# A change to a kernel

A Trainium2 kernel in raw Bass. Each change is traced through the code before it is run; then its result is given, and at the end why.

## The inputs

From the reference program:

~~~python
D_MODEL = 1024
BATCH = 1
SEQ = 512
DEPTH = 2
DEC_BATCH = 8
DEC_SEQ = 4
PAST_LEN = 2048
PAGE_SIZE = 128
HEAD_DIM = 64
N_Q_HEADS = 12
N_KV_HEADS = 4
GQA_GROUP = N_Q_HEADS // N_KV_HEADS
WINDOW = 128
Q_BLOCK = WINDOW
ROPE_THETA = 10000.0
CONV_CH = N_Q_HEADS * HEAD_DIM
CONV_W = 3
N_MEM = 256
N_X_HEADS = 4
X_DIM = N_X_HEADS * HEAD_DIM
D_FF = 4 * D_MODEL
N_MIXERS = 2
N_ATT_LAYERS = (DEPTH + 1) // 2
N_CONV_LAYERS = DEPTH // 2
ATT_IN = N_Q_HEADS * HEAD_DIM + 2 * N_KV_HEADS * HEAD_DIM + X_DIM
CONV_IN = 3 * CONV_CH + X_DIM
MIX_OUT = CONV_CH + X_DIM
EPS = 1e-6
NEG = -1e30
kernel_name = "hybrid_swa_sink_shortconv_memxattn_step"
_drawn_inputs = setup_inputs
def setup_inputs(seed: int = 0) -> dict:
    key = jax.random.key(seed)
    ks = jax.random.split(key, 24)
    f32 = jnp.float32
    def nrm(k, shape, scale=1.0):
        return jax.random.normal(k, shape, f32) * scale
    def gain(k, shape):
        return 1.0 + 0.05 * jax.random.normal(k, shape, f32)
    return {
        "x_prompt": nrm(ks[0], (BATCH, SEQ, D_MODEL)),
        "x_sample": nrm(ks[1], (DEC_BATCH, DEC_SEQ, D_MODEL)),
        "mem_prompt": nrm(ks[2], (BATCH, N_MEM, D_MODEL)),
        "cache_swa_k": nrm(ks[3], (N_ATT_LAYERS, DEC_BATCH, WINDOW, N_KV_HEADS, HEAD_DIM)),
        "cache_swa_v": nrm(ks[4], (N_ATT_LAYERS, DEC_BATCH, WINDOW, N_KV_HEADS, HEAD_DIM)),
        "state_conv": nrm(ks[5], (N_CONV_LAYERS, DEC_BATCH, CONV_W - 1, CONV_CH)),
        "cache_mem_k": nrm(ks[6], (DEPTH, DEC_BATCH, N_MEM, N_X_HEADS, HEAD_DIM)),
        "cache_mem_v": nrm(ks[7], (DEPTH, DEC_BATCH, N_MEM, N_X_HEADS, HEAD_DIM)),
        "norm_mix": gain(ks[8], (DEPTH, D_MODEL)),
        "w_in_att": nrm(ks[9], (N_ATT_LAYERS, D_MODEL, ATT_IN), D_MODEL ** -0.5),
        "q_norm_att": gain(ks[10], (N_ATT_LAYERS, HEAD_DIM)),
        "k_norm_att": gain(ks[11], (N_ATT_LAYERS, HEAD_DIM)),
        "sinks": nrm(ks[12], (N_ATT_LAYERS, N_Q_HEADS), 0.5),
        "w_in_conv": nrm(ks[13], (N_CONV_LAYERS, D_MODEL, CONV_IN), D_MODEL ** -0.5),
        "conv_w": nrm(ks[14], (N_CONV_LAYERS, CONV_W, CONV_CH), CONV_W ** -0.5),
        "norm_mem": gain(ks[15], (DEPTH, D_MODEL)),
        "w_mem_kv": nrm(ks[16], (DEPTH, D_MODEL, 2 * X_DIM), D_MODEL ** -0.5),
        "q_norm_x": gain(ks[17], (DEPTH, HEAD_DIM)),
        "k_norm_x": gain(ks[18], (DEPTH, HEAD_DIM)),
        "w_out": nrm(ks[19], (DEPTH, MIX_OUT, D_MODEL), MIX_OUT ** -0.5),
        "norm_mlp": gain(ks[20], (DEPTH, D_MODEL)),
        "w_up": nrm(ks[21], (DEPTH, D_MODEL, D_FF), D_MODEL ** -0.5),
        "w_down": nrm(ks[22], (DEPTH, D_FF, D_MODEL), D_FF ** -0.5),
    }
def setup_inputs(seed=0):
    import zlib
    import numpy as np
    out = dict(_drawn_inputs(seed))
    spreads = {}
    factors = {'q_norm_att': 5.609, 'sinks': 8.0, 'q_norm_x': 8.0}
    for name, (base, spread) in spreads.items():
        noise = np.random.default_rng([zlib.crc32(name.encode()), seed]).standard_normal(out[name].shape)
        drawn = base * np.exp(spread * noise) if base else spread * noise
        out[name] = __import__('jax').numpy.asarray(drawn.astype(out[name].dtype))
    for name, factor in factors.items():
        out[name] = (out[name] * factor).astype(out[name].dtype)
    return out
~~~

## The kernel

This version passes the check below. Parts that the changes do not touch are left out, as marked.

~~~python
from contextlib import ExitStack
import numpy as np
import concourse.bass as bass
from concourse import mybir
D = 1024
SEQ = 512
SB, ST = 8, 4
NS = SB * ST
NT = SEQ + NS
HALF = NT // 2
KC = D // 128
NMEM = 256
HD = 64
NQH, NKV, NXH = 12, 4, 4
GRP = NQH // NKV
# ... lines 16 to 18 left out
WROW = 2 * GRP * ST
# ... lines 20 to 22 left out
SCALE = HD ** -0.5
# ... lines 24 to 40 left out
C_MASKS = C_MASKP + 256
C_BLK = C_MASKS + 132
# ... lines 43 to 46 left out
def build_kernel(nc, xT, memT, wst, cst, rope, swakT, swav, xkT, xv, yT, o_kp, o_vp, o_cp, o_mk, o_mv,
# ... lines 48 to 58 left out
    X, _ = place("x_res", [128, KC, NT])
# ... lines 60 to 70 left out
    at_s = at_v + 2 * (SEQ + 8) * 4
# ... lines 72 to 87 left out
    pts, _ = place("pts", [128, 2, 4 * 4 * WROW], at=at_tmp + 2 * SB * (128 + WROW) * 4)
# ... lines 89 to 91 left out
    memv, _ = place("memv", [128, 2, 2, NXH * HD])
    vp, at_vp = place("vp", [128, 4, NKV * HD])
    vn, _ = place("vn", [128, NKV * HD])
# ... lines 95 to 97 left out
    vb, at_vb = place("vb", [128, SB, NKV * HD])
# ... lines 99 to 102 left out
    sm = [sm01[:, 0], sm01[:, 1], sm2[:, :, :]]
# ... lines 104 to 107 left out
    with ExitStack() as ctx:
        def sem(name):
            return ctx.enter_context(nc.semaphore(name))
        zps = [ctx.enter_context(nc.psum_tensor(f"zps{i}", [128, 2, 512], f32)) for i in range(2)]
        tps = ctx.enter_context(nc.psum_tensor("tps", [128, 2, 512], f32))
        ops = ctx.enter_context(nc.psum_tensor("ops", [128, 2, 512], f32))
# ... lines 114 to 118 left out
        ld = {n: sem("ld_" + n) for n in ("con", "con2", "mem0", "mem1", "x", "rope", "kt", "vb", "kx0", "kx1", "vx0", "vx1")}
# ... lines 120 to 129 left out
        g_s, g_max, g_sink, g_exp, g_p, g_t, g_pt, g_o, g_ohi, g_olo = (
# ... lines 131 to 148 left out
        def zp(slot, n=HALF):
            return zps[slot][:, :, 0:n]
# ... lines 151 to 157 left out
        NORMS = [("mem", l, c) for l in range(2) for c in range(2)]
# ... lines 159 to 164 left out
        def norm_src(n):
            kind, l, i = NORMS[n]
            return tmp[:, 4, i * 256:(i + 1) * 256] if kind == "mem" else Zs[l][:, i, :]
        def norm_gain(n):
            kind, l, i = NORMS[n]
            return 4 + l if kind == "mem" else (2 + l if kind == "qx" else (1 if i < 2 else 0))
        def norm_panel(n):
# ... lines 172 to 180 stand in the diff
        def units(j):
            return {"swa": GRP, "xp": 4, "ss": 4, "sx": 1}[GR[j][0]]
        def width(j):
            kind, a, b = GR[j]
            return (128 if a == 0 else 256) if kind == "swa" else (132 if kind == "ss" else 256)
# ... lines 186 to 219 stand in the diff
                parts.append((lambda A, of: A[:, hp * 3:hp * 3 + 3, a * 128:(a + 1) * 128],
                              ops[:, hp, 0:384].rearrange("p (g t) -> p g t", g=3)))
# ... lines 222 to 228 stand in the diff
                    rows = ops[r:r + 64, c, 0:SB * WROW].rearrange("p (b f g t) -> p f g b t", b=SB, f=2, t=ST)
                    parts.append((lambda A, of, r=r, c=c: A[r:r + 64, c * GRP:(c + 1) * GRP, SEQ:NT].rearrange(
                        "p g (b t) -> p g b t", b=SB), rows[:, h % 2]))
                else:
                    rows = ops[r:r + 64, c, XCOL:512].rearrange("p (b k t) -> p b k t", b=SB, t=ST)
                    parts.append((lambda A, of, r=r, to=6 + c: samples(A, of, r, to), rows[:, :, h, :]))
            return parts
        O0_READY = [max(n for n in range(P_L0) if k in product_chunks(n)) + 1 for k in range(KC)]
        O1_ORDER = [0, 1, 2, 3, 4, 6, 7, 5]
        def at_s(j):
            return 4 + 3 * (j - G_L1)
        L1 = range(G_L1, len(GR))
        block = ctx.enter_context(nc.Block())
        @block.sync
        def _(sp):
            for i in range(2):
                sp.dma_start(memx[:, 4 * i:4 * i + 4, :], memT[:, 4 * i:4 * i + 4, :]).then_inc(ld[f"mem{i}"], 16)
# ... lines 246 to 254 left out
        def _(pe):
            tfree, ofree = [None], [None]
            def take(cell):
                if cell[0] is not None:
                    pe.wait_ge(*cell[0])
            def panel(q, p, hi, lo, c0=0, c1=NT, ready=None, guard=True, order=range(KC), between=None):
# ... lines 261 to 267 left out
                for j, k in enumerate(order):
# ... lines 269 to 275 left out
                    if j == KC - 1:
                        mm.then_inc(z_full[slot], 1)
                    if between is not None:
                        between(j)
            def colsum(n, cols):
# ... lines 281 to 284 left out
                for h in range(parts):
                    mm = pe.matmul(tps[:, h, 0:w], ones, pacc[:, h * w:(h + 1) * w], start=True, stop=True)
                mm.then_inc(s_full, 1)
                tfree[0] = (s_sd, n)
            def headsum(n):
# ... lines 290 to 293 left out
                for h in range(parts):
                    mm = pe.matmul(tps[:, h, 0:w], headones, tmp[:, n % 2, h * w:(h + 1) * w], start=True, stop=True)
                mm.then_inc(n_ms, 1)
                tfree[0] = (n_sd, n + 1)
            def swapped(r):
                pe.wait_ge(n_out, N_ATT + r + 1)
                take(ofree)
                for h in range(2):
                    mm = pe.matmul(ops[:, h, 0:HALF], swap, z0[:, r, h * HALF:(h + 1) * HALF], start=True, stop=True)
                mm.then_inc(r_sw, 1)
                ofree[0] = (r_out, r + 1)
            def turn_memv(n):
                l, c = n // 2, n % 2
                taken(pe, Q_MEM + l, 2 + c)
                take(ofree)
                for t in range(2):
                    mm = pe.transpose(ops[:, t, 0:128], tmp[:, 5, c * 256 + t * 128:c * 256 + (t + 1) * 128], ident)
                mm.then_inc(v_t, 1)
                ofree[0] = (v_out, n + 1)
            def turn_v(c):
                taken(pe, Q_ATT + 2, 2 + c)
                take(ofree)
                for t in range(4):
                    pe.transpose(ops[:, 0, t * 128:(t + 1) * 128], z0[:, 10 + c, t * 128:(t + 1) * 128], ident)
                pe.transpose(ops[0:NS, 1, 0:128], z0[:, 10 + c, SEQ:NT], ident).then_inc(v_t, 1)
# ... lines 319 to 329 stand in the diff
                if j < 4:
# ... lines 331 to 337 stand in the diff
                    elif kind == "xp":
                        pe.wait_ge(n_out, N_QX[a] + 2)
                        mm = pe.matmul(out, Zs[a][:, (8 if a == 0 else 0) + b // 2, u * 128:(u + 1) * 128],
                                       memkz[:, a, b, :], start=True, stop=True)
                    elif kind == "ss":
                        pe.wait_ge(kt_new, 2)
                        pe.wait_ge(qp_rdy, 1)
                        for bb in range(4):
                            at = u * 4 * (128 + WROW) + bb * 128
                            mm = pe.matmul(out, qwin.rearrange("p k r -> p (k r)")[:, at:at + 128],
                                           kt[:, u // 2, u % 2 * 4 + bb, :], start=(bb == 0), stop=(bb == 3))
                    else:
                        pe.wait_ge(qp_rdy, 2 + a)
                        for hb in range(2):
                            pe.wait_ge(ld[f"kx{hb}"], 16 * (a + 1))
                            for hp in range(2):
                                for bb in range(4):
                                    c = (hb * 4 + bb) * 128
                                    mm = pe.matmul(out, (qpad0, qpad1)[a][:, hp, c:c + 128], kxs[hb][:, hp, bb, :],
                                                   start=(hb == 0 and hp == 0 and bb == 0),
                                                   stop=(hb == 1 and hp == 1 and bb == 3))
                mm.then_inc(g_s, 1)
            def turn_p(j):
                pe.wait_ge(g_p, j + 1)
                take(tfree)
                for u in range(units(j)):
                    for t in range(width(j) // 128):
                        mm = pe.transpose(tps[:, t, u * 128:(u + 1) * 128], sm[j % 3][:, u, t * 128:(t + 1) * 128], ident)
                    if GR[j][0] == "ss":
                        mm = pe.transpose(tps[0:NS, 1, u * 128:(u + 1) * 128], sm[j % 3][:, u, 160:192], ident)
                mm.then_inc(g_t, 1)
# ... lines 369 to 414 stand in the diff
                    for hp in hps:
                        for t in range(2):
                            mm = pe.matmul(ops[:, hp, XCOL + s_ * 16:XCOL + s_ * 16 + 16],
                                           vxs[s_ // 4][:, t, s_ % 4, hp * 128:(hp + 1) * 128],
# ... lines 419 to 433 stand in the diff
                        panel(q0, 0, *act_hl[l], ready=ready, order=order)
                    else:
                        panel(q0 + m // 4, m % 4, *act_hl[l])
            def mlp_group(q, l, u0, first=None, stat=None):
                for m in range(8):
                    panel(q + m // 4, m % 4, *act_hl[1 - l], ready=first if m == 0 else None)
# ... lines 440 to 443 left out
            def mlp(q0, l, first, stat):
                mlp_group(q0, l, 32 * l, first, stat)
# ... lines 446 to 449 left out
            pe.wait_ge(ld["con2"], 16)
# ... lines 451 to 461 left out
            for i in range(12):
                panel(Q_ATT + i // 4, i % 4, *act_hl[0], ready=normed(0) if i == 0 else None)
                if i == 0:
                    turn_memv(3)
                    colsum(2, NT)
                if 1 <= i <= 10:
# ... lines 468 to 473 stand in the diff
            out_proj(Q_OUT0, 0, lambda k: (g_olo, O0_READY[k]), range(KC))
            mlp(Q_MLP0, 0, normed(1), 3)
            def between_sx(k):
                mm = values_sx(1, (k,), (0, 1))
                if k == SB - 1:
                    mm.then_inc(g_o, 1)
            for i in range(20):
                panel(Q_CONV + i // 4, i % 4, *act_hl[1], ready=normed(2) if i == 0 else None,
                      between=between_sx if i == at_s(J_SX[1]) + 4 else None)
# ... lines 483 to 486 left out
                for j in L1:
                    if i == at_s(j) + 2:
                        turn_p(j)
                    if i == at_s(j) + 3 and j != J_SX[1]:
                        values(j)
                for j in L1:
                    if i == at_s(j):
                        scores(j)
# ... lines 495 to 497 left out
        def _(dve):
            chained = [0]
            def link(ins):
                chained[0] += 1
                ins.then_inc(ch, 1)
# ... lines 503 to 509 left out
            def take_scaled(q, p, out, cols=NT):
                full(dve, q, p)
                if cols > 512:
                    ins = dve.tensor_tensor(halves(out), zp(p % 2), halves(rstd[:, :]), ALU.mult)
                else:
                    ins = dve.tensor_tensor(out, zps[p % 2][:, 0, 0:cols], rstd[:, 0:cols], ALU.mult)
                ins.then_inc(z_free[p % 2], 1)
# ... lines 517 to 520 left out
            def head_norm(n):
# ... lines 522 to 527 left out
                if kind == "mem":
                    dve.wait_ge(mkz_zero, 1)
                    for hf in range(2):
                        r = slice(64 * hf, 64 * hf + 64)
                        ins = dve.scalar_tensor_tensor(out=memkz[r, l, 2 * i + hf, :], in0=src[r],
                                                       scalar=hgain(norm_gain(n), r.start, r.stop),
                                                       in1=tmp[r, 3, 0:cols], op0=ALU.mult, op1=ALU.mult)
                else:
                    ins = dve.scalar_tensor_tensor(out=src, in0=src, scalar=hgain(norm_gain(n)), in1=tmp[:, 3, :],
                                                   op0=ALU.mult, op1=ALU.mult)
                ins.then_inc(n_out, 1)
            def rotary_sin(r):
# ... lines 540 to 542 left out
                dve.tensor_tensor(halves(tmp[:, 5, :]), ops[:, :, 0:HALF], halves(cs[:, 1, :]), ALU.mult).then_inc(r_sin, 1)
            def spread_keys(r):
                dve.wait_ge(r_out, r + 1)
                dve.wait_ge(kz_zero, 1)
                for hf in range(2):
                    s = slice(64 * hf, 64 * hf + 64)
                    ins = dve.tensor_copy(kz[s, 2 * r + hf, :], z0[s, r, 0:SEQ])
                ins.then_inc(kz_rdy, 1)
            def turned_v(n):
                dve.wait_ge(v_t, n + 1)
                if n < 4:
                    l, c = n // 2, n % 2
                    dve.tensor_copy(memv[:, l, :, c * 128:(c + 1) * 128], ops[:, :, 0:128]).then_inc(v_out, 1)
                else:
                    c = n - 4
                    link(dve.tensor_copy(vp[:, :, c * 128:(c + 1) * 128], ops[:, 0, :].rearrange("p (t d) -> p t d", t=4)))
                    dve.tensor_copy(vn[0:NS, c * 128:(c + 1) * 128], ops[0:NS, 1, 0:128]).then_inc(v_out, 1)
# ... lines 560 to 569 left out
            def maxes(j):
                kind, a, b = GR[j]
                n, w = units(j), width(j)
                dve.wait_ge(g_s, j + 1)
                if j >= 3:
# ... lines 575 to 581 stand in the diff
                        mask = con[:, C_MASKS:C_MASKS + 132]
# ... lines 583 to 589 stand in the diff
                    dve.wait_ge(g_max, j + 1)
                    dve.tensor_tensor(st[:, j % 3, 2, 0:n], st[:, j % 3, 0, 0:n], nsink[:, n0:n0 + n],
                                      ALU.subtract).then_inc(g_sink, 1)
            def normalise(j):
                kind = GR[j][0]
                n, w, b = units(j), width(j), j % 3
                dve.wait_ge(g_exp, j + 1)
                total = st[:, b, 1, 0:n]
                if first_sink(j) is not None:
                    link(dve.tensor_tensor(st[:, b, 3, 0:n], total, st[:, b, 2, 0:n], ALU.add))
                    total = st[:, b, 3, 0:n]
                link(dve.reciprocal(st[:, b, 4, 0:n], total))
                for u in range(n):
                    ins = dve.tensor_scalar(sm[b][:, u, 0:w], sm[b][:, u, 0:w], st[:, b, 4, u:u + 1], None, ALU.mult)
                if kind == "ss":
                    link(ins)
                    for u in range(n):
                        own = sm[b][:, u, 128:132].unsqueeze(1).broadcast_to([128, SB, ST])
                        blk = con[:, C_BLK + u % 2 * SB:C_BLK + (u % 2 + 1) * SB].unsqueeze(2).broadcast_to([128, SB, ST])
                        ins = dve.tensor_tensor(sm[b][:, u, 160:192].rearrange("p (b t) -> p b t", b=SB), own, blk, ALU.mult)
                ins.then_inc(g_p, 1)
            def product_lo(n):
                dve.wait_ge(g_ohi, n + 1)
                hi, lo = act_hl[0]
                for dst, src in product_parts(n):
# ... lines 615 to 629 stand in the diff
                    residual(q0, m)
                    taken(dve, q0 + m // 4, m % 4)
                    norm_lo(n, m, norm)
            def hidden_lo(l, u, m):
# ... lines 634 to 637 left out
            def mlp_group(q, l, u0, first=False, stat=None, then=None):
                for m in range(8):
# ... lines 640 to 643 left out
                    if m >= 2 or not first:
# ... lines 645 to 667 left out
            dve.wait_ge(ld["con"], 16)
            dve.wait_ge(ld["mem0"], 16)
# ... lines 670 to 691 left out
            dve.wait_ge(ld["rope"], 16)
            dve.wait_ge(ld["con2"], 16)
            for i in range(12):
# ... lines 695 to 700 left out
                if 2 <= i <= 9:
                    rotary_sin(i - 2)
                if 1 <= i <= 10:
# ... lines 704 to 710 stand in the diff
            out_proj(Q_OUT0, 1, 2)
            mlp(Q_MLP0, 0, 3, (2, 1))
            for i in range(20):
# ... lines 714 to 719 left out
                else:
# ... lines 721 to 725 left out
                    if what == 1:
# ... lines 727 to 733 left out
                        dve.tensor_tensor(v[:, 2:SEQ + 2], tmp[:, 4, 0:SEQ], tmp[:, 5, 0:SEQ], ALU.mult)
                        link(dve.tensor_tensor(sconv[:, c, :, 2:ST + 2], by_b(tmp[:, 4, SEQ:NT]), by_b(tmp[:, 5, SEQ:NT]), ALU.mult))
                        y, ys = tmp[:, 0, 0:SEQ], by_b(tmp[:, 0, SEQ:NT])
                        dve.tensor_copy(tails[:, c, :], v[:, SEQ:SEQ + 2]).then_inc(c_tail, 1)
# ... lines 738 to 762 left out
        def _(act):
# ... lines 764 to 774 left out
            def root(src, dst, mean_of, sem_in, n, sem_out, free):
# ... lines 776 to 778 left out
                act.activation(dst, src, ACT.Sqrt, bias=eps, scale=1.0 / mean_of).then_inc(sem_out, 1)
# ... lines 780 to 792 left out
            def norm_hi(n, k, norm):
                copy(act_hl[NORM_TO[n]][0][:, k, :], X[:, k, :], scale=gain(norm, k)).then_inc(a_his, 1)
            def exps(j):
                b, n, w = j % 3, units(j), width(j)
                act.wait_ge(g_max, j + 1)
                for u in range(n):
                    ins = act.activation(sm[b][:, u, 0:w], sm[b][:, u, 0:w], ACT.Exp, bias=st[:, b, 0, u:u + 1],
                                         scale=-1.0, accum_out=st[:, b, 1, u:u + 1])
                if first_sink(j) is not None:
                    act.wait_ge(g_sink, sum(first_sink(i) is not None for i in range(j + 1)))
                    ins = act.activation(st[:, b, 2, 0:n], st[:, b, 2, 0:n], ACT.Exp)
                ins.then_inc(g_exp, 1)
            def probs_out(j):
                kind, a, g = GR[j]
# ... lines 807 to 809 left out
                if kind == "ss":
                    own = (lambda ap, r: ap.rearrange("p (u r) -> p u r", r=r)[:, :, 0:4 * WROW])
                    copy(own(pts[:, 0, :], 4 * WROW), own(tps[:, 0, :], 128))
                    ins = copy(own(pts[0:NS, 1, :], 4 * WROW), own(tps[0:NS, 1, :], 128))
                elif j == J_SX[0]:
                    ins = copy(ptx[:, :, :], tps[:, :, 0:128])
                elif width(j) == 128:
                    ins = copy(pt[:, b, 0, 0:n], tps[:, 0, 0:n])
                else:
                    ins = copy(pt[:, b, :, 0:n], tps[:, :, 0:n])
                ins.then_inc(g_pt, 1)
            def product_out(n):
                act.wait_ge(g_o, n + 1)
                if n == P_L0:
                    act.wait_ge(vn_out, 32)
                for dst, src in product_parts(n):
# ... lines 826 to 838 stand in the diff
                    taken(act, q0 + m // 4, m % 4)
                    norm_hi(n, m, norm)
            def mlp_group(q, l, u0, first=False, stat=None, then=None, last=False):
                for m in range(8):
# ... lines 843 to 846 left out
                    if m >= 2 or not first:
# ... lines 848 to 851 left out
                for m in range(8):
                    split_next(q + (2 + m // 4), m % 4)
                    if then is not None:
                        taken(act, q + 2 + m // 4, m % 4)
                        norm_hi(then[0], m, then[1])
                    if last:
                        taken(act, q + 2 + m // 4, m % 4)
                        act.dma_start(yT[:, m, :], X[:, m, :]).then_inc(y_out, 16)
            def mlp(q0, l, stat, then, last):
                mlp_group(q0, l, 32 * l, first=l == 0, stat=stat)
                with act.Fori(1, GROUPS - 1) as g:
                    mlp_group(g * 4 + q0, l, g * 8 + 32 * l)
                mlp_group(q0 + 4 * (GROUPS - 1), l, 32 * l + 8 * (GROUPS - 1), then=then, last=last)
            def memory_hi(l, k):
                copy(act_hl[1][0][:, k, l * NMEM:(l + 1) * NMEM], memx[:, k, :], scale=gain(4 + l, k)).then_inc(m_hi, 1)
            act.dma_start(con[:, 0:C_IDENT], cst[:, 0:C_IDENT]).then_inc(ld["con"], 16)
            act.wait_ge(ld["con"], 16)
            act.wait_ge(ld["mem0"], 16)
            for k in range(4):
                memory_hi(0, k)
            act.wait_ge(ld["mem1"], 16)
            act.dma_start(con[:, C_IDENT:C_N], cst[:, C_IDENT:C_N]).then_inc(ld["con2"], 16)
            act.dma_start(X[:, :, :], xT).then_inc(ld["x"], 16)
            act.dma_start(cs[:, :, :], rope).then_inc(ld["rope"], 16)
            for k in range(4, KC):
                memory_hi(0, k)
            split_hi(0, 0, first=True)
            memory_hi(1, 0)
            memory_hi(1, 1)
            split_hi(0, 1, first=True)
            act.wait_ge(ld["con2"], 16)
# ... lines 883 to 885 left out
            act.wait_ge(ld["x"], 16)
# ... lines 887 to 895 left out
            for i in range(12):
                split_next(Q_ATT + i // 4, i % 4)
                if i == 0:
                    root_tokens(2, NT)
                if i < 10:
# ... lines 901 to 906 stand in the diff
            mlp(Q_MLP0, 0, 3, (2, 1), False)
            for i in range(20):
                split_next(Q_CONV + i // 4, i % 4)
# ... lines 910 to 913 left out
                if i in (1, 2):
                    root_heads(N_QX[1] + i - 1)
                for j in L1:
                    if i == at_s(j):
# ... lines 918 to 925 stand in the diff
                if c < 6:
                    act.wait_ge(c_o, c + 1)
                copy(act_hl[1][0][:, c, :], oconv[:, c, :] if c < 6 else ocross[:, c - 6, :]).then_inc(c_hi, 1)
# ... lines 929 to 933 left out
        def _(pool):
            n_chain = [0]
            def link(ins):
                n_chain[0] += 1
                ins.then_inc(pool_ch, 1)
                pool.wait_ge(pool_ch, n_chain[0])
            def sum_squares(n, src, cols, before):
                if n > 1:
                    pool.wait_ge(s_full, n - 1)
                for k in range(KC):
                    before(k)
                    x = src[:, k, 0:cols]
                    if k == 0:
                        link(pool.tensor_tensor(pacc[:, 0:cols], x, x, ALU.mult))
                        continue
                    link(pool.tensor_tensor(psq[:, 0:cols], x, x, ALU.mult))
                    ins = pool.tensor_tensor(pacc[:, 0:cols], pacc[:, 0:cols], psq[:, 0:cols], ALU.add)
                    if k < KC - 1:
                        link(ins)
                ins.then_inc(sq_acc, 1)
                pool.wait_ge(sq_acc, n)
            def spread_queries(src, dst):
                for h in range(4):
                    r = slice(64 * (h % 2), 64 * (h % 2) + 64)
                    ins = pool.tensor_copy(dst[r, h // 2, :].rearrange("p (b r) -> p b r", r=144)[:, :, h * 4:h * 4 + 4],
                                           src(h // 2)[r, SEQ:NT].rearrange("p (b t) -> p b t", b=SB))
                ins.then_inc(qp_rdy, 1)
            pool.memset(memkz[:, :, :, :], 0.0).then_inc(mkz_zero, 1)
            for i in range(2):
                pool.wait_ge(ld[f"mem{i}"], 16)
# ... lines 964 to 968 left out
            pool.wait_ge(ld["x"], 16)
            sum_squares(2, X, NT, lambda k: None)
            pool.dma_start(vb[:, :, :], swav).then_inc(ld["vb"], 16)
# ... lines 972 to 974 left out
            pool.dma_start(kt[:, :, :, 0:128], swakT).then_inc(ld["kt"], 16)
# ... lines 976 to 978 left out
            pool.wait_ge(ld["rope"], 16)
# ... lines 980 to 987 left out
            pool.wait_ge(ld["kt"], 16)
            for hp in range(2):
                pool.tensor_copy(kt[:, hp, :, 128:132], z0[:, hp, SEQ:NT].rearrange("p (b t) -> p b t", b=SB)).then_inc(kt_new, 1)
# ... lines 991 to 993 left out
            for c in range(6):
                for hf in range(2):
                    r, at = slice(64 * hf, 64 * hf + 64), (hf * GRP + c % GRP) * ST
                    ins = pool.tensor_copy(qwin[r, c // GRP * SB:(c // GRP + 1) * SB, at:at + ST],
                                           z0[r, 2 + c, SEQ:NT].rearrange("p (b t) -> p b t", b=SB))
            ins.then_inc(qp_rdy, 1)
            pool.wait_ge(kt_new, 2)
            pool.dma_start(o_ks, kt[:, :, :, ST:132]).then_inc(ks_out, 16)
            pool.dma_start(o_kp, z0[:, 0:2, SEQ - 128:SEQ]).then_inc(b_out, 16)
            pool.wait_ge(ld["vb"], 16)
            pool.dma_start(o_vs.rearrange("b s d -> s b d"), vb[ST:128, :, :]).then_inc(vs_out, 16)
            pool.wait_ge(v_out, 6)
            pool.dma_start(o_vn, vn[0:NS, :]).then_inc(vn_out, 16)
            pool.dma_start(o_vp, vp[:, 3, :]).then_inc(vn_out, 16)
            pool.wait_ge(g_s, J_SS + 1)
            pool.wait_ge(ks_out, 16)
            pool.dma_start(kxs[0][:, :, :, :], xkT[0, 0]).then_inc(ld["kx0"], 16)
# ... lines 1011 to 1017 stand in the diff
                if l == 1:
                    pool.wait_ge(n_out, N_QX[1] + 2)
                    pool.memset(qpad1[:, :, :], 0.0).then_inc(pz, 1)
                    pool.wait_ge(pz, 3)
                    spread_queries(lambda hp: z1[:, hp, :], qpad1)
                pool.wait_ge(g_s, J_SX[l] + 1)
                for i in range(2):
                    pool.dma_start(vxs[i][:, :, :, :], xv[l, i]).then_inc(ld[f"vx{i}"], 16)
                if l == 0:
                    for i in range(2):
                        for h in range(NXH):
# ... lines 1029 to 1035 stand in the diff
                    sum_squares(4, X, NT, lambda k: taken(pool, Q_CONV - 2 + k // 4, k % 4))
            pool.wait_ge(c_tail, CONVC)
            pool.dma_start(o_cp, tails[:, :, :]).then_inc(b_out, 16)
            pool.dma_start(o_cs, sconv[:, :, :, ST:ST + 2]).then_inc(b_out, 16)
# ... lines 1040 to 1043 left out
def kernel(**inputs):
# ... lines 1045 to 1051 left out
    order = [(2 * hp + hf) * GRP + g for hp in range(2) for g in range(GRP) for hf in range(2)]
    qcols = np.concatenate([np.arange(h * HD, (h + 1) * HD) for h in order])
    c0, c1, c2 = NQH * HD, (NQH + NKV) * HD, (NQH + 2 * NKV) * HD
    wa = x["w_in_att"][0]
    parts = [x["w_mem_kv"][0], x["w_mem_kv"][1],
             np.concatenate([wa[:, c0:c1], wa[:, qcols], wa[:, c2:], wa[:, c1:c2]], axis=1),
             np.concatenate([x["w_out"][0][qcols], x["w_out"][0][c0:]], axis=0)]
# ... lines 1059 to 1076 left out
    heads = [x["q_norm_att"][0], x["k_norm_att"][0], x["q_norm_x"][0], x["q_norm_x"][1], x["k_norm_x"][0], x["k_norm_x"][1]]
# ... lines 1078 to 1089 left out
    key = np.arange(256)[None, :]
    con[:, C_MASKP:C_MASKP + 256] = np.where((key > p[:, None]) & (key <= p[:, None] + 128), 0.0, NEG / SCALE)
    t, key = (p % ST)[:, None], np.arange(132)[None, :]
# ... lines 1093 to 1129 left out
    vp = r["o_vp"].reshape(1, 1, 128, NKV, HD)
# ... lines 1131 to 1138 left out
~~~

## The check

Each version is built for the chip and then run in the instruction-level simulator with its race detector on. The run must end, and the outputs must be finite and agree with the reference within bounds. A version can fail by a data race, a semaphore race, a deadlock, NaN or inf, wrong values, a read of memory that it has not written, or a refusal by the build. The simulator fills memory that was never written with NaN and refuses most reads of bytes that still belong to an earlier tile. The race detector takes semaphore waits and drains, with what follows from them, as order. Queue order serves between TensorE's matmuls and transposes, except in the row-tile case below; on another engine it does not order a compute instruction's write after an earlier compute instruction's read, whatever the distance. It also counts as data races, when nothing orders them, two engines on one PSUM bank and 32-partition quadrant, reads included; two matmuls from different row tiles of one tiling mode into one bank and quadrant; and two Pool instructions in which different Q7 cores both read or both write the same 16 partitions, the cores being counted from each operand's start partition. A wait on an engine's compute instruction covers its earlier compute instructions. Most reads of SBUF or PSUM bytes last written under another tensor's name are refused, padding included.

## Change 1, to the kernel above

~~~diff
--- before.py
+++ after.py
@@ -172,9 +172,9 @@
             kind, l, i = NORMS[n]
             q0 = {"mem": l, "att": Q_ATT, "qx": Q_ATT if l == 0 else Q_CONV}[kind]
             return q0 + i // 4, i % 4
-        GR = [("swa", blk, kv) for blk in range(SEQ // 128) for kv in range(NKV)]
+        GR = [("swa", blk, kv) for blk in range(SEQ // 128) for kv in ((2, 3, 0, 1) if blk == 1 else range(NKV))]
         GR.insert(4, ("ss", 0, 0))
-        GR.insert(11, ("sx", 0, 0))
+        GR.insert(13, ("sx", 0, 0))
         GR += [("xp", 0, h) for h in range(NXH)]
         G_L1 = len(GR)
         GR += [("sx", 1, 0)] + [("xp", 1, h) for h in range(NXH)]
@@ -186,34 +186,49 @@
         def first_sink(j):
             kind, a, b = GR[j]
             return {"swa": 3 * b, "ss": NQH}.get(kind)
-        def score_banks(j):
-            return zps[j % 2] if j < G_L1 else tps
+        def score_cols(j, u):
+            if j < 2:
+                return ops[:, j, u * 128:(u + 1) * 128]
+            s = zps[j % 2] if j < G_L1 else tps
+            return s[:, u // 2, (u % 2) * 256:(u % 2) * 256 + width(j)]
         J_SS = GR.index(("ss", 0, 0))
         J_SX = [GR.index(("sx", l, 0)) for l in range(2)]
         WITH_SX = range(J_SX[0] + 1, J_SX[0] + 5)
-        assert [GR[j][2] for j in WITH_SX] == [2, 3, 0, 1]
+        assert [GR[j][2] for j in WITH_SX] == [0, 1, 2, 3]
+        assert [GR[j][2] for j in (J_SS - 1, J_SS + 1, J_SS + 4, J_SS + 5)] == [3, 2, 1, 0]
         PRODUCT, last_use, prod_need = [], [None, None], {}
-        for j, (kind, a, b) in enumerate(GR):
-            if j == J_SX[0]:
-                continue
-            pair = kind in ("swa", "xp")
-            banks = [(b // 2) % 2] if pair else [0, 1]
-            if not pair or b % 2 == 0:
-                prod_need[j] = max([last_use[k] for k in banks if last_use[k] is not None], default=None)
-            if not pair or b % 2 == 1:
+        def add_product(key, banks, first=True, last=True):
+            if first:
+                prod_need[key] = max([last_use[k] for k in banks if last_use[k] is not None], default=None)
+            if last:
                 for k in banks:
                     last_use[k] = len(PRODUCT)
-                PRODUCT.append(j)
+                PRODUCT.append(key)
+        for j, (kind, a, b) in enumerate(GR):
+            if kind in ("swa", "xp"):
+                add_product(GR[j], [b // 2], b % 2 == 0, b % 2 == 1)
+            if j in (J_SS, J_SS + 4):
+                hp = (j - J_SS) // 4
+                add_product(("ss", 0, hp), [hp])
+            if j == J_SX[1]:
+                add_product(GR[j], [0, 1])
+        def products_at(j):
+            keys = [GR[j]] if GR[j][0] in ("swa", "xp") and GR[j][2] % 2 == 1 or j == J_SX[1] else []
+            if j in (J_SS, J_SS + 4):
+                keys.append(("ss", 0, (j - J_SS) // 4))
+            return [PRODUCT.index(key) for key in keys]
         XCOL = 512 - 16 * SB
-        P_L0 = sum(j < G_L1 for j in PRODUCT)
+        P_L0 = len(PRODUCT) - 3
         def out_of_banks(n):
             return (g_olo, n + 1) if n < P_L0 else (g_ohi, n + 1)
+        def with_sx(n):
+            return PRODUCT[n] in [GR[j] for j in WITH_SX]
         def product_chunks(n):
-            kind, a, b = GR[PRODUCT[n]]
-            own = list(range(b // 2 * 3, b // 2 * 3 + 3)) + ([6 + b // 2] if PRODUCT[n] in WITH_SX else [])
-            return {"swa": own, "xp": (6 + b // 2,), "ss": range(6), "sx": (6, 7)}[kind]
+            kind, a, b = PRODUCT[n]
+            own = list(range(b // 2 * 3, b // 2 * 3 + 3)) + ([6 + b // 2] if with_sx(n) else [])
+            return {"swa": own, "xp": (6 + b // 2,), "ss": range(b * 3, b * 3 + 3), "sx": (6, 7)}[kind]
         def product_parts(n):
-            kind, a, b = GR[PRODUCT[n]]
+            kind, a, b = PRODUCT[n]
             hp = b // 2
             parts = []
             if kind == "swa":
@@ -222,7 +237,7 @@
             if kind == "xp":
                 parts.append((lambda A, of: A[:, 6 + hp - of, 0:SEQ], ops[:, hp, 0:SEQ]))
             samples = (lambda A, of, r, to: A[r:r + 64, to - of, SEQ:NT].rearrange("p (b t) -> p b t", b=SB))
-            heads = {"ss": range(4), "sx": range(4), "swa": range(2 * hp, 2 * hp + 2) if PRODUCT[n] in WITH_SX else []}
+            heads = {"ss": (2 * b, 2 * b + 1), "sx": range(4), "swa": (2 * hp, 2 * hp + 1) if with_sx(n) else ()}
             for h in heads.get(kind, []):
                 c, r = h // 2, 64 * (h % 2)
                 if kind == "ss":
@@ -319,11 +334,13 @@
                 ofree[0] = (v_out, 5 + c)
             def scores(j):
                 kind, a, b = GR[j]
-                s = score_banks(j)
                 if j < 2:
+                    take(ofree)
+                    ofree[0] = (g_max, j + 1)
+                if j in (2, 3):
                     for p in (2, 3):
                         taken(pe, Q_OUT0 - 1, p)
-                if j < G_L1 and j >= 2:
+                if 4 <= j < G_L1:
                     pe.wait_ge(g_max, j - 1)
                 if j >= G_L1:
                     take(tfree)
@@ -331,7 +348,7 @@
                     pe.wait_ge(kz_rdy, 2)
                     pe.wait_ge(r_out, 5 if b < 2 else 8)
                 for u in range(units(j)):
-                    out = s[:, u // 2, (u % 2) * 256:(u % 2) * 256 + width(j)]
+                    out = score_cols(j, u)
                     if kind == "swa":
                         mm = pe.matmul(out, z0[:, 2 + (b // 2) * 3 + u, a * 128:(a + 1) * 128],
                                        kz[:, b, max(a - 1, 0) * 128:(a + 1) * 128], start=True, stop=True)
@@ -369,46 +386,48 @@
                 tfree[0] = (g_pt, j + 1)
             def values(j):
                 kind, a, b = GR[j]
-                if j == J_SX[0]:
+                if kind in ("ss", "sx"):
                     return
                 pe.wait_ge(g_pt, j + 1)
                 if j < 2:
                     pe.wait_ge(v_out, 6)
                     take(ofree)
-                if prod_need.get(j) is not None:
-                    pe.wait_ge(*out_of_banks(prod_need[j]))
+                if prod_need.get(GR[j]) is not None:
+                    pe.wait_ge(*out_of_banks(prod_need[GR[j]]))
                 probs = pt[:, j % 2]
                 r = 64 * (b % 2)
                 if kind == "swa":
                     tiles = [0] if a == 0 else [a - 1, a]
                     for i, t in enumerate(tiles):
-                        mm = pe.matmul(ops[r:r + 64, (b // 2) % 2, 0:384], vp[:, t, b * 64:(b + 1) * 64],
+                        mm = pe.matmul(ops[r:r + 64, b // 2, 0:384], vp[:, t, b * 64:(b + 1) * 64],
                                        probs[:, i, 0:384], start=(i == 0), stop=(i == len(tiles) - 1))
-                elif kind == "xp":
+                else:
                     for i in range(2):
-                        mm = pe.matmul(ops[r:r + 64, (b // 2) % 2, 0:SEQ], memv[:, a, i, b * 64:(b + 1) * 64],
+                        mm = pe.matmul(ops[r:r + 64, b // 2, 0:SEQ], memv[:, a, i, b * 64:(b + 1) * 64],
                                        probs[:, i, :], start=(i == 0), stop=(i == 1))
-                elif kind == "ss":
-                    pe.wait_ge(ld["vb"], 16)
-                    for hp in range(2):
-                        c0 = hp * SB * WROW
-                        pe.matmul(ops[:, hp, 0:SB * WROW], vn[0:NS, hp * 128:(hp + 1) * 128],
-                                  pts[0:NS, 1, c0:c0 + SB * WROW], start=True, stop=False, skip_group_check=True)
-                        for bb in range(SB):
-                            mm = pe.matmul(ops[:, hp, bb * WROW:(bb + 1) * WROW], vb[:, bb, hp * 128:(hp + 1) * 128],
-                                           pts[:, 0, c0 + bb * WROW:c0 + (bb + 1) * WROW],
-                                           start=False, stop=(bb == SB - 1), skip_group_check=True)
                 if j in WITH_SX:
                     part = (j - WITH_SX[0]) % 2
                     mm = values_sx(0, range(4 * part, 4 * part + 4), [b // 2])
-                if j in PRODUCT:
+                if b % 2 == 1:
                     mm.then_inc(g_o, 1)
+            def values_ss(hp):
+                pe.wait_ge(g_pt, J_SS + 1)
+                pe.wait_ge(ld["vb"], 16)
+                pe.wait_ge(*out_of_banks(prod_need[("ss", 0, hp)]))
+                c0 = hp * SB * WROW
+                pe.matmul(ops[:, hp, 0:SB * WROW], vn[0:NS, hp * 128:(hp + 1) * 128],
+                          pts[0:NS, 1, c0:c0 + SB * WROW], start=True, stop=False, skip_group_check=True)
+                for bb in range(SB):
+                    mm = pe.matmul(ops[:, hp, bb * WROW:(bb + 1) * WROW], vb[:, bb, hp * 128:(hp + 1) * 128],
+                                   pts[:, 0, c0 + bb * WROW:c0 + (bb + 1) * WROW],
+                                   start=False, stop=(bb == SB - 1), skip_group_check=True)
+                mm.then_inc(g_o, 1)
             def values_sx(l, samples, hps):
                 j = J_SX[l]
                 probs = (ptx[:, :, :], pt[:, j % 2])[l]
                 pe.wait_ge(g_pt, j + 1)
                 if l == 1 and samples[0] == 0:
-                    pe.wait_ge(*out_of_banks(prod_need[j]))
+                    pe.wait_ge(*out_of_banks(prod_need[GR[j]]))
                 for hb in sorted({s_ // 4 for s_ in samples}):
                     pe.wait_ge(ld[f"vx{hb}"], 16 * (l + 1))
                 for s_ in samples:
@@ -419,15 +438,17 @@
                                            probs[:, t, s_ * 16:s_ * 16 + 16], start=(t == 0), stop=(t == 1))
                 return mm
             def attention_0():
-                for j in range(G_L1 + 3):
+                for j in range(2, G_L1 + 3):
                     if j < G_L1:
                         scores(j)
-                    if j == 0:
+                    if j == 2:
                         turn_v(1)
-                    if 0 <= j - 2 < G_L1:
+                    if j - 2 < G_L1:
                         turn_p(j - 2)
                     if 0 <= j - 3 < G_L1:
                         values(j - 3)
+                    if j - 3 in (J_SS, J_SS + 4):
+                        values_ss((j - 3 - J_SS) // 4)
             def out_proj(q0, l, ready, order):
                 for m in range(8):
                     if m == 0:
@@ -468,6 +489,9 @@
                     headsum(N_ATT + i - 1)
                 if 2 <= i <= 9:
                     swapped(i - 2)
+                if i == 10:
+                    scores(0)
+                    scores(1)
                 if i == 11:
                     turn_v(0)
             attention_0()
@@ -575,7 +599,6 @@
                     dve.wait_ge(g_t, j - 2)
                 n0 = first_sink(j)
                 for u in range(n):
-                    s = score_banks(j)[:, u // 2, (u % 2) * 256:(u % 2) * 256 + w]
                     if kind == "swa":
                         mask = con[:, C_MASKP + 256 - w:C_MASKP + 256]
                     elif kind == "ss":
@@ -583,7 +606,7 @@
                     else:
                         mask = con[:, C_ZERO:C_ZERO + 1].broadcast_to([128, w])
                     first = 3.0e38 if n0 is None else nsink[:, n0 + u:n0 + u + 1]
-                    ins = dve.tensor_tensor_reduce(out=sm[j % 3][:, u, 0:w], in0=s, in1=mask, scale=-SCALE, scalar=first,
+                    ins = dve.tensor_tensor_reduce(out=sm[j % 3][:, u, 0:w], in0=score_cols(j, u), in1=mask, scale=-SCALE, scalar=first,
                                                    op0=ALU.add, op1=ALU.min, accum_out=st[:, j % 3, 0, u:u + 1])
                 ins.then_inc(g_max, 1)
                 if n0 is not None:
@@ -615,15 +638,16 @@
                     ins = dve.tensor_tensor(dst(lo, 0), src, dst(hi, 0).bitcast(f32), ALU.subtract)
                 ins.then_inc(g_olo, 1)
             def attention_0():
-                for j in range(G_L1 + 4):
+                for j in range(2, G_L1 + 4):
                     if j < G_L1:
                         maxes(j)
-                    if j == 0:
+                    if j == 2:
                         turned_v(5)
-                    if 0 <= j - 1 < G_L1:
+                    if 0 <= j - 4 < G_L1:
+                        for n in products_at(j - 4):
+                            product_lo(n)
+                    if j - 1 < G_L1:
                         normalise(j - 1)
-                    if 0 <= j - 4 < G_L1 and j - 4 in PRODUCT:
-                        product_lo(PRODUCT.index(j - 4))
             def out_proj(q0, n, norm):
                 for m in range(8):
                     split_next(q0 + m // 4, m % 4)
@@ -704,7 +728,11 @@
                     head_norm(N_ATT + i - 1)
                 if i in (3, 4):
                     spread_keys(i - 3)
+                if i == 10:
+                    maxes(0)
+                    maxes(1)
                 if i == 11:
+                    normalise(0)
                     turned_v(4)
             attention_0()
             dve.wait_ge(b_out, 16)
@@ -826,13 +854,14 @@
                     ins = copy(dst(act_hl[0][0], 0) if n < P_L0 else dst(ocross, 6), src)
                 ins.then_inc(g_ohi, 1)
             def attention_0():
-                for j in range(G_L1 + 4):
-                    if 0 <= j - 2 < G_L1:
+                for j in range(2, G_L1 + 3):
+                    if j - 2 < G_L1:
                         probs_out(j - 2)
                     if j < G_L1:
                         exps(j)
-                    if 0 <= j - 3 < G_L1 and j - 3 in PRODUCT:
-                        product_out(PRODUCT.index(j - 3))
+                    if 0 <= j - 3 < G_L1:
+                        for n in products_at(j - 3):
+                            product_out(n)
             def out_proj(q0, n, norm):
                 for m in range(8):
                     split_next(q0 + m // 4, m % 4)
@@ -901,6 +930,9 @@
                     square(N_ATT + i)
                 if 1 <= i <= 10:
                     root_heads(N_ATT + i - 1)
+                if i == 10:
+                    exps(0)
+                    exps(1)
             attention_0()
             act.wait_ge(b_out, 16)
             out_proj(Q_OUT0, 1, 2)
@@ -918,8 +950,9 @@
                         exps(j)
                     if i == at_s(j) + 2:
                         probs_out(j)
-                    if i == at_s(j) + (4 if j == J_SX[1] else 3) and j in PRODUCT:
-                        product_out(PRODUCT.index(j))
+                    if i == at_s(j) + (4 if j == J_SX[1] else 3):
+                        for n in products_at(j):
+                            product_out(n)
             full(act, Q_OUT1 - 1, 3)
             act.wait_ge(g_ohi, len(PRODUCT))
             for n, c in enumerate(O1_ORDER):
@@ -1011,7 +1044,7 @@
             pool.memset(qpad0[:, :, :], 0.0).then_inc(pz, 1)
             pool.wait_ge(pz, 2)
             spread_queries(lambda hp: z0[:, 8 + hp, :], qpad0)
-            pool.wait_ge(g_o, PRODUCT.index(J_SS) + 1)
+            pool.wait_ge(g_o, PRODUCT.index(("ss", 0, 1)) + 1)
             pool.wait_ge(vs_out, 16)
             pool.dma_start(kxs[1][:, :, :, :], xkT[0, 1]).then_inc(ld["kx1"], 16)
             for l in range(2):
@@ -1029,7 +1062,7 @@
                             r = slice(64 * (h % 2), 64 * (h % 2) + 64)
                             pool.dma_start(o_mk[i, h], memkz[r, i, h, :]).then_inc(stored, 16)
                         pool.dma_start(o_mv[i], memv[:, i, :, :]).then_inc(stored, 16)
-                    pool.wait_ge(g_o, PRODUCT.index(WITH_SX[-1]) + 1)
+                    pool.wait_ge(g_o, PRODUCT.index(GR[WITH_SX[-1]]) + 1)
                     for i in range(2):
                         pool.dma_start(kxs[i][:, :, :, :], xkT[1, i]).then_inc(ld[f"kx{i}"], 16)
                     sum_squares(3, X, NT, lambda k: taken(pool, Q_OUT0 + k // 4, k % 4))
~~~

### Trace

1. Hunks in order.
 - `GR`: block 1 becomes kv 2,3,0,1 and ("sx",0,0) moves to index 13.
 - `score_cols` replaces `score_banks`; groups 0 and 1 go to `ops`.
 - `PRODUCT` holds keys; "ss" becomes two products; `products_at`, `with_sx`, `product_chunks` and `product_parts` follow.
 - `scores`: new `ofree` and `g_max` waits, `taken` moved to j 2,3.
 - `values` loses "ss"; `values_ss(hp)` is new.
 - PE, DVE and ACT loops start at 2; groups 0 and 1 are issued at i==10 and `normalise(0)` at i==11. `product_lo` moves ahead of `normalise`.
 - Layer-1 `product_out` and two Pool `g_o` waits use the new keys.

2. Indices by hand. GR 0-3 is block 0; 4 is ss; 5-8 is block 1 as kv 2,3,0,1; 9-12 is block 2; 13 is sx; 14-17 is block 3; 18-21 is xp layer 0. G_L1=22, 22 is sx layer 1, 23-26 is xp layer 1. WITH_SX=14..17 gives [0,1,2,3]. Indices 3,5,8,9 give 3,2,1,0. Both asserts hold.

3. PRODUCT in append order: 0=GR[1], 1=GR[3], 2=ss0, 3=GR[6], 4=GR[8], 5=ss1, 6=GR[10], 7=GR[12], 8=GR[15], 9=GR[17], 10=GR[19], 11=GR[21], 12=GR[22], 13=GR[24], 14=GR[26]. So `P_L0 = len(PRODUCT) - 3` is 12, the layer-0 count. `prod_need`: ss0→0, GR[5]→1, GR[7]→2, ss1→3, GR[9]→4, GR[11]→5, GR[14]→6, GR[16]→7, GR[18]→8, GR[20]→9, GR[22]→11, GR[23] and GR[25]→12.

4. Does PE raise `g_o` in that order? `values` increments when `b % 2 == 1`: groups 1 and 3, then at loop 7 `values(4)` returns and `values_ss(0)` increments, then 6, then at loop 11 `values(8)` followed by `values_ss(1)`. `products_at(8)` is [4,5], the same order, and ACT and DVE walk the same list. Tails: PE reaches `values(21)` at j=24, ACT `products_at(21)` at j=24, DVE at j=25. Layer 1 has `between_sx` for 12, then 24 and 26. Totals agree with `g_ohi, len(PRODUCT)` = 15.

5. Early scores in `ops`. At i=10 `ofree` is `(r_out, 8)` from `swapped(7)`. `scores(0)` does `take(ofree)`, so rotary reads of both banks should be over: `rotary_sin` reads `ops`, and `r_out` is the release the earlier code sets for that bank. The rotary writer of `r_out` is left out. `scores(0)` fills `ops[:, 0, 0:384]`; `scores(1)` first waits `g_max` 1, then fills bank 1. `turn_v(0)` takes `(g_max, 2)` before it overwrites both banks. DVE reads the same `score_cols(j, u)`; block 0 width is 128, so three units fit 384 columns. Operands: keys need `kz_rdy` 2, set by `spread_keys` at i=3,4; queries 2-4 need `r_out` 5, already implied by 8.

6. Can i==10 hang? PE stops in `scores(0)` for `r_out` 8, which needs DVE `rotary_sin(7)` at i=9, before DVE's i=10. DVE `head_norm(N_ATT+9)` needs ACT `root_heads`, which needs PE `headsum(N_ATT+9)`, issued just before `scores(0)`. Then `maxes(0)` waits `g_s` 1, `scores(1)` waits `g_max` 1, `maxes(1)` waits `g_s` 2, and ACT `exps(0)`, `exps(1)` wait `g_max` 1, 2 and `g_sink` 1, 2. DVE at i=11 waits `g_exp` 1. `split_next` is left out, but its call precedes the ACT exps in each trip. No cycle in the printed lines.

7. Start of attention_0. `scores(2)` waits that panels p=2 and 3 of Q_OUT0-1 were taken, which frees both `zps` slots; `scores(3)` follows under the same waits. `scores(4)` reuses zps[0] after `g_max` 3, meaning `maxes(2)`. Right count. `turn_v(1)` waits `v_out` 5 from `turned_v(4)` at DVE i=11, after `normalise(0)`. `maxes(2)` precedes `turned_v(5)`, and `scores(2)` precedes `turn_v(1)`: consistent. `values(0)` waits `v_out` 6, so both `ops` banks are clear.

8. Buffer reuse by DVE and ACT. `maxes(3)` rewrites sm[0] after `g_t` 1, which follows PE's `g_p` 1 wait and therefore `normalise(0)`. This also orders st slot 0. `probs_out(j)` rewrites pt[j%2] after turn_p(j) at PE loop j+2, later than `values(j-2)` at loop j+1. sm01's placement is left out, so whether it shares bytes with something alive at panel 11 cannot be read here.

9. Does an `ops` bank change owner too soon? `values_ss(0)` at loop 7 waits `g_olo` 1, bank 0. `values(5)` waits `g_olo` 2, bank 1. `values(7)` waits `g_olo` 3. `values_ss(1)` waits `g_olo` 4, bank 1; `values(9)` waits 5; `values(11)` waits 6. ACT reads product 5 in bank 1 while DVE may read product 4 in bank 0: separate banks. ACT and DVE on one product are ordered by `g_ohi`. The Trainium skill's PSUM page says `first_mm` clears bits over the bank in the quadrants written; ss0 and ss1 each start only when the bank's previous product has been evacuated, so no open group loses its sum.

10. Cycle through the tightest wait: PE `values(9)` at loop 12 needs `g_olo` 5, DVE loop 12. There DVE does `maxes(12)` (scores(12) already issued, `g_t` 10 from loop 11), then `product_lo(4)`, which needs ACT loop 11: `probs_out(9)`, `exps(11)`, `product_out(4)`. Those need `g_t` 10, `g_max` 12 and `g_o` 5, all from PE or DVE loop 11. `turn_p(10)` at PE loop 12 needs `normalise(10)`, DVE loop 11. `product_lo(5)` needs `g_o` 6 from PE loop 11. It closes, and `product_lo` running before `normalise` is what puts it early enough.

11. Shape of the split ss product. For hp=1, `heads` is (2,3), c=1, rows from `ops[r:r+64, 1, 0:192]`, chunks 3-5, columns SEQ:NT. `values_ss(1)` writes `ops[:, 1, 0:192]` from pts columns 192:384. Matches `product_chunks`. O0_READY becomes 9 for chunks 0-2, 10 for 3-5, 11 for 6, 12 for 7. Products 8 and 9 carry heads 0,1 and 2,3 of sx, and groups 14/15 and 16/17 write banks 0 and 1, columns 384:512.

12. Longer-lived ss operands: vb, vn and pts are now read until PE loop 11. Pool loads kxs[1] after `g_o` ≥ 6, which is ss1. qwin's bytes are at_tmp to +9728, below pts at +9728, and neither region has a printed new writer before loop 11. vxs loads wait `g_s` 14, from scores(13), later on PE than `values_ss(1)`. The skill's tensor page says matmuls start and complete in program order, so that wait covers the reads.

13. Does the sx move starve Pool? `scores(13)` waits `kx1`; Pool issues it after `g_o` 6 at PE loop 11, two loops earlier. The next refill of kxs waits index(GR[17])+1 = 10, after all sx values. No hang.

14. Weighing: no printed line fails. The riskiest new access is `scores(0)`/`scores(1)` into `ops`, closed by `take(ofree)` with `(r_out, 8)`, then `(g_max, j + 1)`, and by `turn_v(0)` taking `(g_max, 2)`. What remains open includes the hidden placement of sm01 and the setup of nsink. The forecast is a pass.

Verdict before the run: it passes the check (chance of passing: 87 in 100).

### Result

The version passed the check.

## Why change 1 passed

A near version deadlocked:

~~~text
DeadlockException: Deadlock detected!
simulate(): machine quiescent with 49 timeline(s) still parked — deadlock:
  core 0 I-1249: parked on SemWait { wait: SyncWait { sync_type: semaphore, id: 119, ant_name: Some("ld_kx1"), wait_mode: sem_ge_imm, wait_value: Some(16), wait_reg: None }, receive_overhead_ns: 29 }
  core 0 I-7253: parked on SemWait { wait: SyncWait { sync_type: semaphore, id: 148, ant_name: Some("g_s"), wait_mode: sem_ge_imm, wait_value: Some(12), wait_reg: None }, receive_overhead_ns: 11 }
[cut]
~~~

From that version to this one (the hunks that bear on the fault; 10 others are left out):

~~~diff
--- before.py
+++ after.py
@@ -175,5 +175,5 @@
         GR = [("swa", blk, kv) for blk in range(SEQ // 128) for kv in ((2, 3, 0, 1) if blk == 1 else range(NKV))]
         GR.insert(4, ("ss", 0, 0))
-        GR.insert(11, ("sx", 0, 0))
+        GR.insert(13, ("sx", 0, 0))
         GR += [("xp", 0, h) for h in range(NXH)]
         G_L1 = len(GR)
@@ -187,10 +187,13 @@
             kind, a, b = GR[j]
             return {"swa": 3 * b, "ss": NQH}.get(kind)
-        def score_banks(j):
-            return zps[j % 2] if j < G_L1 else tps
+        def score_cols(j, u):
+            if j < 2:
+                return ops[:, j, u * 128:(u + 1) * 128]
+            s = zps[j % 2] if j < G_L1 else tps
+            return s[:, u // 2, (u % 2) * 256:(u % 2) * 256 + width(j)]
         J_SS = GR.index(("ss", 0, 0))
         J_SX = [GR.index(("sx", l, 0)) for l in range(2)]
         WITH_SX = range(J_SX[0] + 1, J_SX[0] + 5)
-        assert [GR[j][2] for j in WITH_SX] == [2, 3, 0, 1]
+        assert [GR[j][2] for j in WITH_SX] == [0, 1, 2, 3]
         assert [GR[j][2] for j in (J_SS - 1, J_SS + 1, J_SS + 4, J_SS + 5)] == [3, 2, 1, 0]
         PRODUCT, last_use, prod_need = [], [None, None], {}
~~~

The place most likely to break is the loop between PE and Pool over `kx1`. `scores` for the layer-0 "sx" group does `pe.wait_ge(ld[f"kx{hb}"], 16 * (a + 1))`. Pool starts the `kx1` load only after `pool.wait_ge(g_o, PRODUCT.index(("ss", 0, 1)) + 1)`. That key is product 5, so the wait is for `g_o` 6. PE raises it in `values_ss(1)`, run when `j - 3` is `J_SS + 4` = 8, at loop 11, after that loop's `scores(11)`.

The near version had `GR.insert(11, ...)`. There `scores(11)` is the sx group and waits for `ld_kx1` 16, while `values_ss(1)` stands behind it in PE's own program. Pool waits for PE and PE waits for Pool. The message matches: one instruction is parked on `ld_kx1` at 16. Another is parked on `g_s` at 12, likely DVE's `maxes(11)`, whose `g_s, j + 1` is 12.

`GR.insert(13, ("sx", 0, 0))` moves that wait to `scores(13)`, two loops after `values_ss(1)`. The rule is from the code: a wait must not stand ahead, on the same engine, of the instruction that enables it.

The early scores in `ops` are kept right by `take(ofree)` and `ofree[0] = (g_max, j + 1)`, which makes `turn_v(0)` wait for `maxes(1)`.

On a chip. No chip run of this version is shown, and a pass in the simulator leaves that open.

The trace in hindsight. The forecast was right. Step 13 decided it: `kx1` needs `g_o` 6 from PE loop 11 and is waited for in `scores(13)`, two loops later.

Step 10 is loose once and false once. "product_lo(5) needs g_o 6" holds only through ACT: the code waits `g_ohi, n + 1`, that is `g_ohi` 6, and `product_out(5)`, which raises it, waits for `g_o` 6. False is "is what puts it early enough": `normalise(11)` needs only `g_exp` 12 from ACT loop 11, so by the printed waits the chain closes with either order (not run with only the order swapped).

Steps 5, 6, 8 and 12 lean on left-out lines: the writer of `r_out`, `split_next`, and the placements of `sm01` and `qwin`. The pass settles these for the simulator.

To carry over. When a product is split or delayed and a load is released by its count, find the loop trip that raises the count and check that every wait for that load stands later in the raising engine's program.
